# A change to a kernel

A Trainium2 kernel in raw Bass. Each change is traced through the code before it is run; then its result is given, and at the end why.

## The inputs

From the reference program:

~~~python
D_MODEL = 1024
BATCH = 1
SEQ = 512
DEPTH = 1
DEC_BATCH = 8
DEC_SEQ = 8
PAST_LEN = 4096
PAGE_SIZE = 128
MIX_WIDTH = D_MODEL
POOL_CH = MIX_WIDTH // 2
CONV_CH = MIX_WIDTH - POOL_CH
POOL_WINDOWS = (2, 4, 8, 16)
N_POOL_GROUPS = len(POOL_WINDOWS)
POOL_GROUP = POOL_CH // N_POOL_GROUPS
POOL_BUF = max(POOL_WINDOWS) - 1
CONV_TAPS = 31
CONV_BUF = CONV_TAPS - 1
IN_COLS = POOL_CH + 2 * CONV_CH
N_EXPERTS = 32
TOP_K = 4
D_FF = D_MODEL
SWIGLU_LIMIT = 7.0
SWIGLU_ALPHA = 1.702
MOE_BLOCK = 128
RMS_EPS = 1e-5
LN_EPS = 1e-5
kernel_name = "hymba_pool_conformer_moe_step"
_drawn_inputs = setup_inputs
def setup_inputs(seed: int = 0) -> dict:
    key = jax.random.key(seed)
    ks = jax.random.split(key, 24)
    f = jnp.float32
    nrm = lambda k, shape, s: jax.random.normal(k, shape, f) * s
    return {
        "x_prompt": nrm(ks[0], (BATCH, SEQ, D_MODEL), 1.0),
        "x_sample": nrm(ks[1], (DEC_BATCH, DEC_SEQ, D_MODEL), 1.0),
        "state_pool": nrm(ks[2], (DEPTH, DEC_BATCH, POOL_BUF, POOL_CH), 1.0),
        "state_conv": nrm(ks[3], (DEPTH, DEC_BATCH, CONV_BUF, CONV_CH), 0.5),
        "g_mix": 1.0 + nrm(ks[4], (DEPTH, D_MODEL), 0.1),
        "w_in": nrm(ks[5], (DEPTH, D_MODEL, IN_COLS), D_MODEL ** -0.5),
        "pool_w": nrm(ks[6], (DEPTH, N_POOL_GROUPS, POOL_GROUP, POOL_GROUP), POOL_GROUP ** -0.5),
        "pool_scale": 1.0 + nrm(ks[7], (DEPTH, POOL_CH), 0.1),
        "conv_w": nrm(ks[8], (DEPTH, CONV_TAPS, CONV_CH), CONV_TAPS ** -0.5),
        "conv_b": nrm(ks[9], (DEPTH, CONV_CH), 0.01),
        "conv_ln_g": 1.0 + nrm(ks[10], (DEPTH, CONV_CH), 0.1),
        "conv_ln_b": nrm(ks[11], (DEPTH, CONV_CH), 0.01),
        "w_out": nrm(ks[12], (DEPTH, MIX_WIDTH, D_MODEL), MIX_WIDTH ** -0.5),
        "g_moe": 1.0 + nrm(ks[13], (DEPTH, D_MODEL), 0.1),
        "w_router": nrm(ks[14], (DEPTH, D_MODEL, N_EXPERTS), D_MODEL ** -0.5),
        "b_router": nrm(ks[15], (DEPTH, N_EXPERTS), 0.01),
        "w_gate_up": nrm(ks[16], (DEPTH, N_EXPERTS, D_MODEL, 2 * D_FF), D_MODEL ** -0.5),
        "b_gate_up": nrm(ks[17], (DEPTH, N_EXPERTS, 2 * D_FF), 0.01),
        "w_down": nrm(ks[18], (DEPTH, N_EXPERTS, D_FF, D_MODEL), D_FF ** -0.5),
        "b_down": nrm(ks[19], (DEPTH, N_EXPERTS, D_MODEL), 0.01),
        "g_final": 1.0 + nrm(ks[20], (D_MODEL,), 0.1),
    }
def setup_inputs(seed=0):
    import zlib
    import numpy as np
    out = dict(_drawn_inputs(seed))
    spreads = {}
    factors = {'conv_ln_b': 2.997, 'b_gate_up': 8.0, 'b_down': 8.0, 'b_router': 2.718}
    for name, (base, spread) in spreads.items():
        noise = np.random.default_rng([zlib.crc32(name.encode()), seed]).standard_normal(out[name].shape)
        drawn = base * np.exp(spread * noise) if base else spread * noise
        out[name] = __import__('jax').numpy.asarray(drawn.astype(out[name].dtype))
    for name, factor in factors.items():
        out[name] = (out[name] * factor).astype(out[name].dtype)
    return out
~~~

## The kernel

This version passes the check below. Parts that the changes do not touch are left out, as marked.

~~~python
from contextlib import ExitStack
import concourse.bass as bass
from concourse import mybir
P = 128
F32 = mybir.dt.float32
F32R = mybir.dt.float32r
F16 = mybir.dt.float16
I32 = mybir.dt.int32
U32 = mybir.dt.uint32
ALU = mybir.AluOpType
ACT = mybir.ActivationFunctionType
AX = mybir.AxisListType
WINDOWS = (2, 4, 8, 16)
# ... lines 14 to 23 stand in the diff
                    w_gate_up, b_gate_up, w_down, b_down, g_final,
                    y_prompt, y_sample, pool_prompt, conv_prompt, pool_sample, conv_sample,
                    normed_dram, rows_dram):
    _, SEQ, D = x_prompt.shape
    NB, NT, _ = x_sample.shape
    NS = NB * NT
    T = SEQ + NS
    CH = pool_scale.shape[1]
    G = CH // P
    TAPS = conv_w.shape[1]
    PB, CB = state_pool.shape[2], state_conv.shape[2]
    E = w_router.shape[2]
    K = D // P
    FF = w_down.shape[2]
    KF = FF // P
    rows = [P] * (SEQ // P) + [NS]
    J = len(rows)
    MAX_OVER = TOP_K * T // P
    COLS = E + MAX_OVER + 2
# ... lines 43 to 56 stand in the diff
        br = sb("br", [P, E])
        vecT = sb("vecT", [P, 32])
        cwT = sb("cwT", [P, G, TAPS])
        ident = sb("ident", [P, P])
# ... lines 61 to 67 stand in the diff
        inv = sb("inv", [P, PB])
# ... lines 69 to 75 left out
        v8 = sb("v8", [P, J, 8])
        i8 = sb("i8", [P, J, 8], U32)
        idxf = sb("idxf", [P, J, TOP_K])
# ... lines 79 to 101 stand in the diff
        psu = ps[:, 6:8, :].rearrange("p b n -> p (b n)")
        psd = ps[:, 2:4, :].rearrange("p b n -> p (b n)")
        pst = ps[:, 0:2, :].rearrange("p b n -> p (b n)")
        with ExitStack() as mix:
# ... lines 106 to 108 left out
            shared = mb("shared", [P, 2, G * T])
            u_p = mb("u_p", [P, G, PB + SEQ])
            u_s = mb("u_s", [P, G, NB, PB + NT])
            glu_p = mb("glu_p", [P, G, CB + SEQ])
            glu_s = mb("glu_s", [P, G, NB, CB + NT])
# ... lines 114 to 117 left out
            xT = [mb(f"xT{i}", [P, K, P]) for i in range(2)]
            vec_rows = mb("vec_rows", [32, P])
            poolw = mb("poolw", [P, G, P])
            gmoe = mb("gmoe", [P, D])
            mixT = mb("mixT", [P, K, T])
        xnT = mixT
# ... lines 124 to 130 stand in the diff
        tails = [stage[0][:, 512:1024], stage[1][:, 0:512]]
        newest = [xT[i][:, 0:2, :].rearrange("p k t -> p (k t)").rearrange("p (c t) -> p c t", c=G) for i in range(2)]
        u_flat, z_flat = u_p[:].rearrange("p c t -> p (c t)"), shared[:, 1, :]
        pool_out = [u_flat[:, 0:D], u_flat[:, D:2 * D], z_flat[:, 0:D], z_flat[:, D:2 * D],
                    xT[0][:].rearrange("p k t -> p (k t)")]
# ... lines 136 to 154 stand in the diff
        s_pad = sem("s_pad")
        s_vec = sem("s_vec")
        s_state = sem("s_state")
        s_x = [sem(f"s_x{j}") for j in range(J)]
        s_ring = [sem(f"s_ring{n}") for n in range(RING)]
        s_win = sem("s_win")
        s_hi, s_lo = sem("s_hi"), sem("s_lo")
        s_used = sem("s_used")
        s_wout, s_gmoe, s_biasp, s_dsel = sem("s_wout"), sem("s_gmoe"), sem("s_biasp"), sem("s_dsel")
        s_x_hi, s_x_lo, s_h_hi, s_h_lo = (sem(n) for n in ("s_x_hi", "s_x_lo", "s_h_hi", "s_h_lo"))
        s_poolw, s_router, s_bias, s_gfin = sem("s_poolw"), sem("s_router"), sem("s_bias"), sem("s_gfin")
        s_tsmall, s_small = sem("s_tsmall"), sem("s_small")
        s_ss, s_rs, s_xr, s_tx, s_xnT = (sem(n) for n in ("s_ss", "s_rs", "s_xr", "s_tx", "s_xnT"))
        s_proj, s_sig, s_glu, s_u, s_convp, s_convs, s_z, s_pm, s_pool = (
            sem(n) for n in ("s_proj", "s_sig", "s_glu", "s_u", "s_convp", "s_convs", "s_z", "s_pm", "s_pool"))
        s_tail, s_tailev, s_cache, s_lnf, s_var, s_std, s_nrm, s_lnb, s_conv = (
            sem(n) for n in ("s_tail", "s_tailev", "s_cache", "s_lnf", "s_var", "s_std", "s_nrm", "s_lnb", "s_conv"))
# ... lines 172 to 177 stand in the diff
        s_xg = [sem(f"s_xg{i}") for i in range(2)]
        s_yst = [sem(f"s_yst{i}") for i in range(2)]
        s_gat = [sem(f"s_gat{i}") for i in range(J)]
        s_comb, s_ss3, s_rs3, s_fin, s_out = (sem(n) for n in ("s_comb", "s_ss3", "s_rs3", "s_fin", "s_out"))
        s_L = sem("s_L")
        s_hrst = [sem(f"s_hrst{i}") for i in range(2)]
        s_tout = [sem(f"s_tout{i}") for i in range(2)]
        s_newest = sem("s_newest")
        s_half, s_halfev = sem("s_half"), sem("s_halfev")
        s_row = sem("s_row")
# ... lines 188 to 194 stand in the diff
        def dn_chunk(i0, last=False):
            return 12 * i0 + (8 if last else 16)
# ... lines 197 to 223 stand in the diff
            sp.dma_start(br[:], b_router.to_broadcast([P, E])).then_inc(s_router, 16)
            sp.dma_start(gmoe[:], g_moe.to_broadcast([P, D])).then_inc(s_gmoe, 16)
            sp.dma_start(pool_sample[0, :, 0:PB - NT, :], state_pool[0, :, NT:, :]).then_inc(s_cache, 16)
            sp.dma_start(conv_sample[0, :, 0:CB - NT, :], state_conv[0, :, NT:, :]).then_inc(s_cache, 16)
# ... lines 228 to 236 stand in the diff
                for k in range(GU_CHUNKS):
                    load(gu_chunk(i0) + k, it, w[:, k, :], 1)
# ... lines 239 to 253 left out
            sp.wait_ge(s_down, 2 + 2 * nit)
# ... lines 255 to 262 stand in the diff
        def _(g):
            g.memset(ident[:], 0.0).then_inc(s_pad, 1)
            g.memset(before[:], 1.0).then_inc(s_pad, 1)
# ... lines 266 to 269 left out
            g.memset(L[:], 0.0).then_inc(s_pad, 1)
# ... lines 271 to 286 stand in the diff
                g.wait_ge(s_idx, n + 1)
# ... lines 288 to 312 left out
            scatter(0, nit)
# ... lines 314 to 330 stand in the diff
            act.wait_ge(s_small, 5)
# ... lines 332 to 371 left out
            act.activation(out=lnr[:, 0, :], in_=mv[:, :, 1], func=ACT.Sqrt, bias=eps[:]).then_inc(s_std, 1)
            for j in range(J):
                act.wait_ge(s_lnb, j + 1)
# ... lines 375 to 384 stand in the diff
                               bias=eps[0:r, :]).then_inc(s_ss2, 1)
                act.wait_ge(s_hr, j + 1)
                act.dma_start(normed_dram[j * P:j * P + r, :], row_buf[j % 2][0:r, :]).then_inc(s_hrst[j % 2], 16)
                for half in range(2):
                    act.wait_ge(s_rt, 2 * j + half + 1)
# ... lines 390 to 405 stand in the diff
            def h_high(i0, it):
# ... lines 407 to 411 left out
            def result(i0, it):
                act.wait_ge(s_row, i0 + 1 + 2 * it)
                act.wait_ge(s_down, i0 + 1 + 2 * it)
# ... lines 415 to 422 stand in the diff
                            h_high(i0 - 1, it)
                if i0 >= 1:
                    for m in range(DN_CHUNKS):
# ... lines 426 to 438 stand in the diff
# ... lines 439 to 446 left out
            def store(j):
                act.wait_ge(s_fin, j + 1)
                dst = y_prompt[0, j * P:(j + 1) * P, :] if j < J - 1 else y_sample.rearrange("b t d -> (b t) d")
                act.dma_start(dst, h[0:rows[j], j, :]).then_inc(s_out, 16)
            for j in range(J):
# ... lines 452 to 456 left out
                act.activation(out=ss[0:r, 1, j:j + 1], in_=ss[0:r, 0, j:j + 1], func=ACT.Sqrt, scale=1.0 / D,
                               bias=eps[0:r, :]).then_inc(s_ss3, 1)
                if j:
# ... lines 460 to 465 stand in the diff
            def link(ins):
# ... lines 467 to 474 stand in the diff
            dve.wait_ge(s_ss, J + 1)
            link(dve.reciprocal(ss[:, 2, :], ss[:, 1, :]))
# ... lines 477 to 549 left out
            for j in range(J):
# ... lines 551 to 553 left out
                dve.tensor_scalar(sig_p[j % 2][0:r, 0:CH], ps[0:r, bank, :], mv[0:r, j, 0:1], lnr[0:r, 1, j:j + 1],
                                  ALU.subtract, ALU.mult).then_inc(s_nrm, 1)
            for j in range(J):
# ... lines 557 to 562 stand in the diff
                dve.wait_ge(s_log, j + 1)
                dve.tensor_tensor(L[0:r, j, :], ps[0:r, 4, j * E:(j + 1) * E], br[0:r, :], ALU.add).then_inc(s_L, 1)
# ... lines 565 to 570 stand in the diff
                dve.wait_ge(s_op, j + 1)
# ... lines 572 to 578 left out
                dve.scalar_tensor_tensor(out=row_buf[j % 2][0:r, :], in0=h[0:r, j, :], scalar=ss[0:r, 3, j:j + 1],
# ... lines 580 to 658 stand in the diff
                    dve.wait_ge(s_xg[b], 16 * (i0 // 2) + 16 * it)
                dve.tensor_copy(idx_cur[b][:], slot_tok[:, bass.ds(i0 + 2 * it, 1)]).then_inc(s_idx, 1)
            def places(i0, it):
# ... lines 662 to 664 left out
                dve.tensor_copy(row_cur[b][:], slot_row[:, bass.ds(i0 + 2 * it, 1)]).then_inc(s_row, 1)
            def select(i0, it):
# ... lines 667 to 676 stand in the diff
                                  ALU.subtract).then_inc(s_x_lo, 1)
# ... lines 678 to 682 left out
            def swiglu(i0, it):
# ... lines 684 to 689 left out
                dve.scalar_tensor_tensor(out=up_s, in0=up_s, scalar=1.0, in1=sig_s, op0=ALU.add, op1=ALU.mult).then_inc(s_hdn, 1)
# ... lines 691 to 698 stand in the diff
                        low_part(dn_chunk(i0 - 1) + m, it)
# ... lines 700 to 703 left out
# ... lines 704 to 713 stand in the diff
# ... lines 714 to 735 left out
# ... lines 736 to 742 stand in the diff
# ... lines 743 to 762 left out
            for c in range(G):
# ... lines 764 to 767 left out
                for a in range(2):
                    last = pe.transpose(ps[:, 5 + 2 * a, c * n:(c + 1) * n], sc_rows[:, a, c * P:(c + 1) * P], ident[0:n, 0:n])
# ... lines 770 to 776 stand in the diff
                elif q < 4:
                    pe.wait_ge(s_u, 4 * (q - 1))
# ... lines 779 to 785 stand in the diff
                        last = pe.matmul(ps[:, 6 + q % 2, a * NS:(a + 1) * NS], lhsT=w[:, k, :], rhs=xnT[:, k, SEQ:T],
                                         start=k == 0, stop=k == K - 1)
# ... lines 788 to 862 left out
# ... lines 863 to 889 stand in the diff
# ... lines 890 to 901 left out
            def product(banks, hi, lo, whi, wlo, stop):
                for lhs, w in ((hi, whi), (hi, wlo), (lo, whi)):
                    for n in range(banks.shape[1]):
                        last = pe.matmul(banks[:, n, :], lhsT=lhs, rhs=w[:, n * 512:(n + 1) * 512], start=False,
                                         stop=stop and lhs is lo)
                return last
            def gate_up(i0, it):
# ... lines 909 to 913 left out
                for n in range(4):
                    pe.matmul(ps[:, 4 + n, :], lhsT=sel_cur[b][:], rhs=bias[:, n * 512:(n + 1) * 512], start=True, stop=False)
# ... lines 916 to 922 stand in the diff
            def down(i0, it, last_block=False):
# ... lines 924 to 931 left out
                for k in range(KF):
                    c = dn_chunk(i0, last_block) + k // 2
# ... lines 934 to 945 stand in the diff
# ... lines 946 to 980 left out
~~~

## The check

Each version is built for the chip and then run in the instruction-level simulator with its race detector on. The run must end, and the outputs must be finite and agree with the reference within bounds. A version can fail by a data race, a semaphore race, a deadlock, NaN or inf, wrong values, a read of memory that it has not written, or a refusal by the build. The simulator fills memory that was never written with NaN and refuses most reads of bytes that still belong to an earlier tile.

## Change 1, to the kernel above

~~~diff
--- before.py
+++ after.py
@@ -14,10 +14,10 @@
 TOP_K = 4
 RMS_EPS = 1e-5
 LN_EPS = 1e-5
-NO_ROW = 1 << 16
 LIMIT = 7.0
 ALPHA = 1.702
-RING = 4
+RING = 6
+PARTS = 4
 SLOT = 2048
 def hybrid_moe_step(nc, x_prompt, x_sample, state_pool, state_conv, g_mix, w_in, pool_w, pool_scale,
                     conv_w, conv_b, conv_ln_g, conv_ln_b, w_out, g_moe, w_router, b_router,
@@ -43,14 +43,15 @@
     GU_CHUNKS, DN_CHUNKS = K, KF // 2
     IN_CHUNKS = 6
     assert D == 1024 and CH == 512 and FF == D and SEQ == 512 and NS == 64
-    assert GU_CHUNKS % RING == 0 and DN_CHUNKS == RING
+    NEGATIVE = 2
     HALF = 4
+    EARLY = 2
     with ExitStack() as ctx:
         def sb(name, shape, dt=F32):
             return ctx.enter_context(nc.sbuf_tensor(name, shape, dt))
         def sem(name):
             return ctx.enter_context(nc.semaphore(name))
-        ring = sb("ring", [P, RING, SLOT])
+        ring = sb("ring", [P, PARTS, SLOT])
         h = sb("h", [P, J, D])
         row_buf = [sb(f"row_buf{i}", [P, D]) for i in range(2)]
         router = sb("router", [P, K, E])
@@ -61,7 +62,6 @@
         before = sb("before", [P, P], F16)
         ones = sb("ones", [P, P], F16)
         iota_s = sb("iota_s", [P, P])
-        tokid = sb("tokid", [P, J])
         base1 = sb("base1", [P, E])
         part = sb("part", [2 * E, 1])
         low = sb("low", [2 * E, 1])
@@ -79,23 +79,28 @@
         mask = sb("mask", [P, J, E], F16)
         gates = sb("gates", [P, J, TOP_K])
         gsum = sb("gsum", [P, 2, J])
-        over = sb("over", [P, 5, E])
+        over4 = sb("over4", [E, J - 1])
+        over = sb("over", [E, 1])
+        over_before = sb("over_before", [E, E + 1], F16)
+        passed = sb("passed", [P, E])
+        shift = sb("shift", [P, E])
+        moved = sb("moved", [P, J, E])
         dest = sb("dest", [P, J, E])
-        dest4 = sb("dest4", [P, J, TOP_K])
         desti = sb("desti", [P, 3, J, TOP_K], I32)
         dmod = sb("dmod", [P, 2, J, TOP_K])
-        nth = sb("nth", [P, TOP_K])
-        none = sb("none", [P, COLS])
-        tok_f = sb("tok_f", [P, COLS])
-        blk_e = sb("blk_e", [P, COLS])
+        score4 = sb("score4", [P, J, TOP_K])
+        limits = sb("limits", [E, J - 1])
+        further = sb("further", [P, E])
+        number = sb("number", [P, J, TOP_K])
+        off = sb("off", [P, COLS])
         blk_i = sb("blk_i", [1, COLS], I32)
+        cmp_sum = sb("cmp_sum", [P, COLS - E])
         selm = sb("selm", [2 * E, COLS])
         slot_tok = sb("slot_tok", [P, COLS], U32)
         slot_row = sb("slot_row", [P, COLS], U32)
         idx_cur = [sb(f"idx_cur{i}", [P, 1], U32) for i in range(2)]
         row_cur = [sb(f"row_cur{i}", [P, 1], U32) for i in range(2)]
         sel_cur = [sb(f"sel_cur{i}", [2 * E, P], F32R) for i in range(2)]
-        nit_f = sb("nit_f", [P, 2])
         nit_i = sb("nit_i", [P, 2], I32)
         ps = ctx.enter_context(nc.psum_tensor("ps", [P, 8, 512], F32))
         psg = ps[:, 4:6, :].rearrange("p b n -> p (b n)")
@@ -124,7 +129,7 @@
         yT = mixT
         conv = shared[:, 0, :].rearrange("p (c t) -> p c t", c=G)
         z = shared[:, 1, :].rearrange("p (c t) -> p c t", c=G)
-        junk = shared[:, 0, 0:D]
+        junk = [xT[i][:].rearrange("p k t -> p (k t)") for i in range(2)]
         cw_rows = stage[0][0:TAPS, CH:2 * CH]
         sp_rows = stage[0][0:NB * PB, 0:CH]
         sc_rows = stage[1][0:NB // 2 * CB, :].rearrange("p (a n) -> p a n", a=2)
@@ -136,19 +141,22 @@
         diag = row_buf[0][:, 0:J * P].rearrange("p (j t) -> p j t", j=J)
         spare = mixT[:, :, :].rearrange("p k t -> p (k t)")
         oh = spare[:, 2048:2048 + J * TOP_K * E].rearrange("p (j k e) -> p j k e", j=J, k=TOP_K)
-        cmp = spare[:, 3072:3072 + (COLS - E) * E].rearrange("p (n e) -> p n e", e=E)
-        inA = spare[:, 3840:3840 + TOP_K * P // 2].bitcast(F16).rearrange("p (k s) -> p k s", k=TOP_K)
-        inB = spare[:, 4096:4096 + TOP_K * COLS].bitcast(F16).rearrange("p (k a n) -> p k a n", k=TOP_K, a=2)
-        w_hi = sb("w_hi", [P, RING, SLOT], F32R)
-        w_lo = sb("w_lo", [P, RING, SLOT], F32R)
+        inA = spare[:, 2688:2688 + J * TOP_K * P // 2].bitcast(F16).rearrange("p (j k s) -> p j k s", j=J, k=TOP_K)
+        inB = spare[:, 3968:3968 + J * TOP_K * COLS // 2].bitcast(F16).rearrange("p (j k n) -> p j k n", j=J, k=TOP_K)
+        cmp = spare[:, 2048:2048 + (COLS - E) * E].rearrange("p (n e) -> p n e", e=E)
+        raw_gu = glu_p[:].rearrange("p c t -> p (c t)")[0:2 * E, 0:2 * FF]
+        raw_dn = glu_s[:].rearrange("p c b t -> p (c b t)")[0:2 * E, 0:D]
+        ring_more = sb("ring_more", [P, RING - PARTS, SLOT])
         swi = sb("swi", [P, 3 * FF])
+        x_hi = sb("x_hi", [P, K, P], F32R)
         bias = sb("bias", [2 * E, 2 * FF + D], F32R)
-        x_hi, x_lo = sb("x_hi", [P, K, P], F32R), sb("x_lo", [P, K, P], F32R)
+        w_hi = sb("w_hi", [P, PARTS, SLOT], F32R)
+        w_lo = sb("w_lo", [P, PARTS, SLOT], F32R)
+        x_lo = sb("x_lo", [P, K, P], F32R)
         h_hi, h_lo = sb("h_hi", [P, KF, P], F32R), sb("h_lo", [P, KF, P], F32R)
         y_sb = [sb(f"y_sb{i}", [P, D]) for i in range(2)]
         gfin = sb("gfin", [P, D])
         gate_s, up_s, sig_s = (swi[:, n * FF:(n + 1) * FF] for n in range(3))
-        bias_raw = swi[0:2 * E, :]
         gmixT = vecT[:, 0:8]
         pscale, convb, lng, lnb = (vecT[:, 16 + 4 * n:20 + 4 * n] for n in range(4))
         s_cst = sem("s_cst")
@@ -172,6 +180,7 @@
         s_op, s_h, s_ss2, s_rs2, s_hr, s_rt, s_hnT, s_log, s_mask = (
             sem(n) for n in ("s_op", "s_h", "s_ss2", "s_rs2", "s_hr", "s_rt", "s_hnT", "s_log", "s_mask"))
         s_vs, s_exp, s_rank, s_ab, s_inv, s_tab = (sem(n) for n in ("s_vs", "s_exp", "s_rank", "s_ab", "s_inv", "s_tab"))
+        s_count, s_over, s_prefix = sem("s_count"), sem("s_over"), sem("s_prefix")
         s_idx, s_sel, s_txd, s_gu, s_gs, s_free, s_act, s_hdn = (
             sem(n) for n in ("s_idx", "s_sel", "s_txd", "s_gu", "s_gs", "s_free", "s_act", "s_hdn"))
         s_thd, s_down, s_y = (sem(n) for n in ("s_thd", "s_down", "s_y"))
@@ -188,7 +197,7 @@
         s_issued = sem("s_issued")
         s_chain = sem("s_chain")
         block = ctx.enter_context(nc.Block(no_gpsimd_drain=True))
-        RING_BASE = [64, 64, 32, 32]
+        RING_BASE = [64, 64, 32, 32, 0, 0]
         PER_LOOP = 2 * (GU_CHUNKS + DN_CHUNKS)
         def gu_chunk(i0):
             return 0 if i0 == 0 else 12 * i0 - 4
@@ -197,27 +206,30 @@
         def landed(c0, it):
             return RING_BASE[c0 % RING] + 16 * (c0 // RING + 1) + 16 * PER_LOOP // RING * it
         def choices(j):
-            s = 2 * j % RING
+            s = 2 * j % PARTS
             return ring[0:rows[j], s:s + 2, :].rearrange("p s n -> p (s n)")
         def n_loops(eng):
             eng.wait_ge(s_tab, 2)
             return eng.value_load(nit_i[0:1, 1:2], min_val=E // 2 - 1, max_val=(E + MAX_OVER) // 2 - 1)
-        def chunk_view(s, a):
-            return ring[:, s, :].rearrange("p (a n) -> p a n", a=a)
+        def raw(c0):
+            s = c0 % RING
+            return ring[:, s, :] if s < PARTS else ring_more[:, s - PARTS, :]
         @block.sync
         def _(sp):
             for j in range(J):
                 src = x_prompt[0, j * P:(j + 1) * P, :] if j < J - 1 else x_sample.rearrange("b t d -> (b t) d")
                 sp.dma_start(h[0:rows[j], j, :], src).then_inc(s_x[j], 16)
+            for v, r, a in ((g_mix, 0, 8), (g_moe, 8, 8), (pool_scale, 16, 4), (conv_b, 20, 4), (conv_ln_g, 24, 4), (conv_ln_b, 28, 4)):
+                sp.dma_start(vec_rows[r:r + a, :], v[0].rearrange("(k p) -> k p", p=P)).then_inc(s_vec, 16)
             win = w_in[0].rearrange("(k p) n -> p k n", p=P)
             for q in range(IN_CHUNKS):
-                if q >= RING:
-                    sp.wait_ge(s_win, q - RING + 1)
+                if q >= PARTS:
+                    sp.wait_ge(s_win, q - PARTS + 1)
                 for a in range(2):
                     col = (2 * q + a) * P if q < G // 2 else CH + (a * G + q - G // 2) * P
-                    dst = ring[:, q % RING, a * K * P:(a + 1) * K * P].rearrange("p (k n) -> p k n", k=K)
-                    sp.dma_start(dst, win[:, :, col:col + P]).then_inc(s_ring[q % RING], 16)
-                if q == RING - 1:
+                    dst = ring[:, q % PARTS, a * K * P:(a + 1) * K * P].rearrange("p (k n) -> p k n", k=K)
+                    sp.dma_start(dst, win[:, :, col:col + P]).then_inc(s_ring[q % PARTS], 16)
+                if q == PARTS - 1:
                     sp.dma_start(poolw[:], pool_w[0].rearrange("g p n -> p g n")).then_inc(s_poolw, 16)
                     sp.dma_start(wout[:], w_out[0].rearrange("(k p) n -> p k n", p=P)).then_inc(s_wout, 16)
             sp.dma_start(router[:], w_router[0].rearrange("(k p) n -> p k n", p=P)).then_inc(s_router, 16)
@@ -228,9 +240,11 @@
             def load(c0, it, src, a):
                 if c0 >= RING:
                     sp.wait_ge(s_lo, c0 - RING + 1 + PER_LOOP * it)
+                elif c0 < PARTS:
+                    sp.wait_ge(s_win, (5, 6, 3, 4)[c0])
                 else:
-                    sp.wait_ge(s_win, (5, 6, 3, 4)[c0])
-                dst = chunk_view(c0 % RING, a) if a > 1 else ring[:, c0 % RING, :]
+                    sp.wait_ge(s_op, J)
+                dst = raw(c0).rearrange("p (a n) -> p a n", a=a) if a > 1 else raw(c0)
                 sp.dma_start(dst, src).then_inc(s_ring[c0 % RING], 16)
             def load_gu(i0, it, e):
                 w = w_gate_up[0, bass.ds(e, 1), :, :].rearrange("a (k p) n -> p (a k) n", p=P)
@@ -255,8 +269,8 @@
             sp.wait_ge(s_yst[0], 16 * (nit + 1))
             sp.wait_ge(s_yst[1], 16 * (nit + 1))
             for j in range(J):
-                if j >= RING // 2:
-                    sp.wait_ge(s_comb, TOP_K * (j - RING // 2 + 1))
+                if j >= PARTS // 2:
+                    sp.wait_ge(s_comb, TOP_K * (j - PARTS // 2 + 1))
                 sp.dma_start(choices(j), rows_dram[j * P * TOP_K:(j * P + rows[j]) * TOP_K, :].rearrange("(p k) n -> p (k n)", k=TOP_K)
                              ).then_inc(s_gat[j], 16)
         @block.gpsimd
@@ -271,16 +285,23 @@
             g.memset(eps[:], RMS_EPS).then_inc(s_pad, 1)
             g.memset(ones[:], 1.0).then_inc(s_cst, 1)
             g.iota(iota_s[:], pattern=[[1, P]], base=0, channel_multiplier=0, allow_small_or_imprecise_dtypes=True).then_inc(s_cst, 1)
-            g.iota(tokid[:], pattern=[[P, J]], base=0, channel_multiplier=1, allow_small_or_imprecise_dtypes=True).then_inc(s_cst, 1)
             g.iota(base1[:], pattern=[[P, E]], base=0, channel_multiplier=0, allow_small_or_imprecise_dtypes=True).then_inc(s_cst, 1)
             g.iota(part[:], pattern=[[0, 1]], base=0, channel_multiplier=1, allow_small_or_imprecise_dtypes=True).then_inc(s_cst, 1)
-            g.iota(nth[:], pattern=[[1, TOP_K]], base=1, channel_multiplier=0, allow_small_or_imprecise_dtypes=True).then_inc(s_cst, 1)
+            for j0, j1, off in ((0, NEGATIVE, NEGATIVE * P * TOP_K), (NEGATIVE, J, NEGATIVE * P * TOP_K - 1)):
+                g.iota(number[:, j0:j1, :], pattern=[[P * TOP_K, j1 - j0], [1, TOP_K]], base=j0 * P * TOP_K - off,
+                       channel_multiplier=TOP_K, allow_small_or_imprecise_dtypes=True).then_inc(s_cst, 1)
+            g.iota(limits[:], pattern=[[P, J - 1]], base=P, channel_multiplier=0, allow_small_or_imprecise_dtypes=True).then_inc(s_cst, 1)
+            g.iota(further[:], pattern=[[-P, E]], base=P * (E - 1), channel_multiplier=0, allow_small_or_imprecise_dtypes=True).then_inc(s_cst, 1)
             g.iota(inv[:], pattern=[[1, PB]], base=1, channel_multiplier=0, allow_small_or_imprecise_dtypes=True).then_inc(s_cst, 1)
             g.wait_ge(s_pad, 8)
             g.affine_select(out=ident[:], in_=ident[:], compare_op=ALU.not_equal, fill=1.0, base=0,
                             pattern=[[-1, P]], channel_multiplier=1).then_inc(s_cst, 1)
             g.affine_select(out=before[:], in_=before[:], compare_op=ALU.is_gt, fill=0.0, base=0,
                             pattern=[[1, P]], channel_multiplier=-1).then_inc(s_cst, 1)
+            g.dma_start(cw_rows, conv_w[0]).then_inc(s_state, 16)
+            g.dma_start(sp_rows, state_pool[0].rearrange("b r c -> (b r) c")).then_inc(s_state, 16)
+            for a in range(2):
+                g.dma_start(sc_rows[:, a, :], state_conv[0, a * NB // 2:(a + 1) * NB // 2].rearrange("b r c -> (b r) c")).then_inc(s_state, 16)
             def gather(n0, it):
                 n = n0 + 2 * it
                 b = n0 % 2
@@ -314,17 +335,10 @@
             scatter(1, nit)
         @block.scalar
         def _(act):
-            for n, (v, a) in enumerate(((g_mix, 8), (g_moe, 8), (pool_scale, 4), (conv_b, 4), (conv_ln_g, 4), (conv_ln_b, 4))):
-                r = (0, 8, 16, 20, 24, 28)[n]
-                act.dma_start(vec_rows[r:r + a, :], v[0].rearrange("(k p) -> k p", p=P)).then_inc(s_vec, 16)
-            act.dma_start(cw_rows, conv_w[0]).then_inc(s_state, 16)
-            act.dma_start(sp_rows, state_pool[0].rearrange("b r c -> (b r) c")).then_inc(s_state, 16)
-            for a in range(2):
-                act.dma_start(sc_rows[:, a, :], state_conv[0, a * NB // 2:(a + 1) * NB // 2].rearrange("b r c -> (b r) c")).then_inc(s_state, 16)
             act.wait_ge(s_pad, 8)
             for j in range(J):
                 act.wait_ge(s_x[j], 16)
-                act.activation(out=junk[0:rows[j], :], in_=h[0:rows[j], j, :], func=ACT.Square,
+                act.activation(out=junk[j % 2][0:rows[j], :], in_=h[0:rows[j], j, :], func=ACT.Square,
                                accum_out=ss[0:rows[j], 0, j:j + 1]).then_inc(s_ss, 1)
                 act.wait_ge(s_ss, j + 1)
             act.activation(out=ss[:, 1, :], in_=ss[:, 0, :], func=ACT.Sqrt, scale=1.0 / D, bias=eps[:]).then_inc(s_ss, 1)
@@ -375,10 +389,20 @@
                 for c in range(G):
                     act.activation(out=yT[:, G + c, j * P:j * P + rows[j]], in_=ps[:, 4 + j % 2, c * P:c * P + rows[j]],
                                    func=ACT.Silu, scale=lng[:, c:c + 1], bias=lnb[:, c:c + 1]).then_inc(s_conv, 1)
+            def high(c0, it):
+                act.wait_ge(s_ring[c0 % RING], landed(c0, it))
+                if c0 >= PARTS:
+                    act.wait_ge(s_used, c0 - PARTS + 1 + PER_LOOP * it)
+                act.activation(out=w_hi[:, c0 % PARTS, :], in_=raw(c0), func=ACT.Copy).then_inc(s_hi, 1)
+            for n in range(2):
+                act.wait_ge(s_tout[n], 32)
+            for a in range(2):
+                act.dma_start(raw_gu[a * E:(a + 1) * E, :], b_gate_up[0]).then_inc(s_bias, 16)
+                act.dma_start(raw_dn[a * E:(a + 1) * E, :], b_down[0]).then_inc(s_bias, 16)
             for j in range(J):
                 r = rows[j]
                 act.wait_ge(s_h, J + j + 1)
-                act.activation(out=junk[0:r, :], in_=h[0:r, j, :], func=ACT.Square,
+                act.activation(out=junk[j % 2][0:r, :], in_=h[0:r, j, :], func=ACT.Square,
                                accum_out=ss[0:r, 0, j:j + 1]).then_inc(s_ss2, 1)
                 act.wait_ge(s_ss2, 2 * j + 1)
                 act.activation(out=ss[0:r, 1, j:j + 1], in_=ss[0:r, 0, j:j + 1], func=ACT.Sqrt, scale=1.0 / D,
@@ -390,16 +414,17 @@
                     act.activation(out=xT[j % 2][:, HALF * half:HALF * half + HALF, 0:r],
                                    in_=ps[:, half, :].rearrange("p (k t) -> p k t", k=HALF)[:, :, 0:r],
                                    func=ACT.Copy).then_inc(s_hnT, 1)
-            for a in range(2):
-                act.dma_start(bias_raw[a * E:(a + 1) * E, 0:2 * FF], b_gate_up[0]).then_inc(s_bias, 16)
-                act.dma_start(bias_raw[a * E:(a + 1) * E, 2 * FF:], b_down[0]).then_inc(s_bias, 16)
+                if j == 0:
+                    act.wait_ge(s_bias, 64)
+                    act.activation(out=bias[:, 0:2 * FF], in_=raw_gu, func=ACT.Copy).then_inc(s_biasp, 1)
+                    act.activation(out=bias[:, 2 * FF:], in_=raw_dn, func=ACT.Copy).then_inc(s_biasp, 1)
+                elif j <= EARLY:
+                    high(j - 1, 0)
+            act.wait_ge(s_biasp, 3)
+            for c in range(EARLY, PARTS):
+                high(c, 0)
             act.wait_ge(s_vs, 1)
-            act.activation(out=gates[:], in_=dmod[:, 0], func=ACT.Exp).then_inc(s_exp, 1)
-            def high(c0, it):
-                act.wait_ge(s_ring[c0 % RING], landed(c0, it))
-                if c0 >= RING:
-                    act.wait_ge(s_used, c0 - RING + 1 + PER_LOOP * it)
-                act.activation(out=w_hi[:, c0 % RING, :], in_=ring[:, c0 % RING, :], func=ACT.Copy).then_inc(s_hi, 1)
+            act.activation(out=gates[:], in_=score4[:], func=ACT.Exp).then_inc(s_exp, 1)
             def x_high(i0, it):
                 act.wait_ge(s_txd, i0 + 1 + 2 * it)
                 act.activation(out=x_hi[:].rearrange("p k t -> p (k t)"), in_=pst, func=ACT.Copy).then_inc(s_x_hi, 1)
@@ -415,8 +440,9 @@
                 act.activation(out=y_sb[i0 % 2][:], in_=psd, func=ACT.Copy).then_inc(s_y, 1)
             def step(i0, it):
                 for k in range(GU_CHUNKS):
-                    high(gu_chunk(i0) + k, it)
-                    if k == RING - 1:
+                    if i0 or k >= PARTS:
+                        high(gu_chunk(i0) + k, it)
+                    if k == GU_CHUNKS // 2 - 1:
                         if i0 >= 2:
                             result(i0 - 2, it)
                         if i0 >= 1:
@@ -426,13 +452,9 @@
                         high(dn_chunk(i0 - 1) + m, it)
                 x_high(i0 + 1, it)
                 silu(i0, it)
-            act.wait_ge(s_cache, 32)
-            for n in range(2):
-                act.wait_ge(s_tout[n], 32)
-            act.wait_ge(s_bias, 64)
-            act.activation(out=bias[:], in_=bias_raw, func=ACT.Copy).then_inc(s_biasp, 1)
             x_high(0, 0)
             step(0, 0)
+            act.wait_ge(s_tab, 1)
             step(1, 0)
             nit = n_loops(act)
             with act.Fori(0, nit) as it:
@@ -460,6 +482,7 @@
                     store(j - 1)
             store(J - 1)
             act.wait_ge(s_out, 16 * J)
+            act.wait_ge(s_cache, 32)
         @block.vector
         def _(dve):
             chain = [0]
@@ -467,8 +490,12 @@
                 chain[0] += 1
                 ins.then_inc(s_chain, 1)
                 dve.wait_ge(s_chain, chain[0])
-            dve.wait_ge(s_cst, 9)
+            dve.wait_ge(s_cst, 11)
             link(dve.reciprocal(inv[:], inv[:]))
+            link(dve.tensor_scalar(low[:], part[:], float(E), float(-E), ALU.is_ge, ALU.mult))
+            link(dve.tensor_tensor(low[:], low[:], part[:], ALU.add))
+            dve.tensor_scalar(selm[:, 0:E], iota_s[0:2 * E, 0:E], low[:], None, ALU.is_equal)
+            dve.tensor_copy(blk_i[:, 0:E], iota_s[0:1, 0:E])
             dve.wait_ge(s_tsmall, 1)
             dve.tensor_copy(vecT[:], ps[:, 6, 0:32]).then_inc(s_small, 1)
             dve.wait_ge(s_small, 1)
@@ -557,6 +584,10 @@
                 r = rows[j]
                 dve.wait_ge(s_halfev, j + 1)
                 dve.tensor_tensor(h[0:r, j, :], h[0:r, j, :], pool_out[j][0:r, :], ALU.add).then_inc(s_h, 1)
+            def low_part(c0, it):
+                dve.wait_ge(s_hi, c0 + 1 + PER_LOOP * it)
+                dve.tensor_tensor(w_lo[:, c0 % PARTS, :], raw(c0), w_hi[:, c0 % PARTS, :].bitcast(F32),
+                                  ALU.subtract).then_inc(s_lo, 1)
             dve.wait_ge(s_gmoe, 16)
             def topk(j):
                 r = rows[j]
@@ -565,6 +596,11 @@
                 dve.wait_ge(s_L, j + 1)
                 link(dve.max(v8[:, j, :], L[:, j, :]))
                 link(dve.max_index(i8[:, j, :], v8[:, j, :], L[:, j, :]))
+                link(dve.tensor_copy(idxf[:, j, :], i8[:, j, 0:TOP_K]))
+                link(dve.tensor_tensor(oh[:, j], iota_s[:, 0:E].unsqueeze(1).to_broadcast([P, TOP_K, E]),
+                                       idxf[:, j, :].unsqueeze(2).to_broadcast([P, TOP_K, E]), ALU.is_equal))
+                with nc.allow_low_precision(reason="sums of at most one 1"):
+                    dve.tensor_reduce(mask[:, j, :], oh[:, j].rearrange("p k e -> p e k"), AX.X, ALU.add).then_inc(s_mask, 1)
             dve.wait_ge(s_router, 32)
             for j in range(J):
                 r, b = rows[j], 6 - 4 * (j % 2)
@@ -580,79 +616,60 @@
                                          in1=gmoe[0:r, :], op0=ALU.mult, op1=ALU.mult).then_inc(s_hr, 1)
                 if j >= 1:
                     topk(j - 1)
+                if j == 1:
+                    dve.wait_ge(s_biasp, 2)
+                    dve.tensor_tensor(bias[E:2 * E, 0:2 * FF], raw_gu[E:2 * E, :], bias[E:2 * E, 0:2 * FF].bitcast(F32), ALU.subtract)
+                    dve.tensor_tensor(bias[E:2 * E, 2 * FF:], raw_dn[E:2 * E, :], bias[E:2 * E, 2 * FF:].bitcast(F32),
+                                      ALU.subtract).then_inc(s_biasp, 1)
+                elif j >= 2 and j < 2 + EARLY:
+                    low_part(j - 2, 0)
             topk(J - 1)
-            dve.tensor_tensor(dmod[:, 0], v8[:, :, 0:TOP_K], v8[:, :, 0:1].to_broadcast([P, J, TOP_K]), ALU.subtract).then_inc(s_vs, 1)
-            link(dve.tensor_copy(idxf[:], i8[:, :, 0:TOP_K]))
-            for j in range(J):
-                last = dve.tensor_tensor(oh[:, j], iota_s[:, 0:E].unsqueeze(1).to_broadcast([P, TOP_K, E]),
-                                         idxf[:, j, :].unsqueeze(2).to_broadcast([P, TOP_K, E]), ALU.is_equal)
-            link(last)
-            with nc.allow_low_precision(reason="sums of at most one 1"):
-                for j in range(J):
-                    last = dve.tensor_reduce(mask[:, j, :], oh[:, j].rearrange("p k e -> p e k"), AX.X, ALU.add)
-                last.then_inc(s_mask, 1)
-            dve.wait_ge(s_exp, 1)
-            link(dve.tensor_reduce(gsum[:, 0, :], gates[:], AX.X, ALU.add))
-            link(dve.reciprocal(gsum[:, 1, :], gsum[:, 0, :]))
-            link(dve.tensor_tensor(gates[:], gates[:], gsum[:, 1, :].unsqueeze(2).to_broadcast([P, J, TOP_K]), ALU.mult))
+            dve.tensor_tensor(score4[:], v8[:, :, 0:TOP_K], v8[:, :, 0:1].to_broadcast([P, J, TOP_K]), ALU.subtract).then_inc(s_vs, 1)
+            dve.wait_ge(s_count, 1)
+            link(dve.tensor_tensor(over4[:], ps[0:E, 2, 0:J - 1], limits[:], ALU.is_gt))
+            link(dve.tensor_reduce(over[:], over4[:], AX.X, ALU.add))
+            dve.tensor_scalar(over_before[:], before[0:E, 0:E + 1], over[:], None, ALU.mult).then_inc(s_over, 1)
             dve.wait_ge(s_rank, 1)
-            cnt = ps[:, 5, J * E:(J + 1) * E]
-            link(dve.tensor_scalar(over[:, 0, :], cnt, float(P), None, ALU.is_gt))
-            for b in range(2, J):
-                link(dve.scalar_tensor_tensor(out=over[:, 0, :], in0=cnt, scalar=float(b * P), in1=over[:, 0, :],
-                                              op0=ALU.is_gt, op1=ALU.add))
-            link(dve.tensor_copy(over[:, 1, :], over[:, 0, :]))
-            src, sh = 1, 1
-            while sh < E:
-                dst = 3 - src
-                dve.tensor_copy(over[:, dst, 0:sh], over[:, src, 0:sh])
-                link(dve.tensor_tensor(over[:, dst, sh:], over[:, src, sh:], over[:, src, 0:E - sh], ALU.add))
-                src, sh = dst, 2 * sh
-            total = over[:, src, :]
-            link(dve.tensor_tensor(over[:, 3, :], total, over[:, 0, :], ALU.subtract))
-            link(dve.tensor_scalar(over[:, 3, :], over[:, 3, :], float(P), float(P * (E - 1)), ALU.mult, ALU.add))
-            link(dve.tensor_tensor(over[:, 4, :], over[:, 3, :], base1[:], ALU.subtract))
-            for j in range(J):
-                rank = ps[:, 5, j * E:(j + 1) * E]
-                link(dve.scalar_tensor_tensor(out=dest[:, j, :], in0=rank, scalar=float(P), in1=over[:, 4, :],
-                                              op0=ALU.is_ge, op1=ALU.mult))
-                link(dve.tensor_tensor(dest[:, j, :], dest[:, j, :], rank, ALU.add))
-                link(dve.tensor_tensor(dest[:, j, :], dest[:, j, :], base1[:], ALU.add))
-                link(dve.tensor_tensor(oh[:, j], oh[:, j], dest[:, j, :].unsqueeze(1).to_broadcast([P, TOP_K, E]), ALU.mult))
-                link(dve.tensor_reduce(dest4[:, j, :], oh[:, j], AX.X, ALU.add))
-            link(dve.tensor_copy(desti[:, 0], dest4[:]))
+            rank = ps[:, 5, 0:J * E].rearrange("p (j e) -> p j e", j=J)
+            dve.tensor_tensor(dest[:], rank, base1[:].unsqueeze(1).to_broadcast([P, J, E]), ALU.add)
+            dve.wait_ge(s_prefix, 1)
+            link(dve.scalar_tensor_tensor(out=shift[:], in0=ps[:, 3, 0:E], scalar=float(P), in1=further[:], op0=ALU.mult, op1=ALU.add))
+            link(dve.scalar_tensor_tensor(out=moved[:], in0=rank, scalar=float(P), in1=shift[:].unsqueeze(1).to_broadcast([P, J, E]),
+                                          op0=ALU.is_ge, op1=ALU.mult))
+            link(dve.tensor_tensor(dest[:], dest[:], moved[:], ALU.add))
+            link(dve.tensor_tensor(oh, oh, dest[:].unsqueeze(2).to_broadcast([P, J, TOP_K, E]), ALU.mult))
+            with nc.allow_low_precision(reason="whole numbers"):
+                link(dve.tensor_reduce(desti[:, 0], oh, AX.X, ALU.add))
             dve.tensor_scalar(desti[:, 1], desti[:, 0], 7, None, ALU.arith_shift_right)
             link(dve.tensor_scalar(desti[:, 2], desti[:, 0], P - 1, None, ALU.bitwise_and))
-            dve.tensor_copy(dmod[:, 1], desti[:, 1])
-            link(dve.tensor_copy(dmod[:, 0], desti[:, 2]))
-            for j in range(J):
-                if j:
-                    dve.wait_ge(s_inv, j)
-                dve.tensor_tensor(inA, iota_s[:].unsqueeze(1).to_broadcast([P, TOP_K, P]),
-                                  dmod[:, 0, j, :].unsqueeze(2).to_broadcast([P, TOP_K, P]), ALU.is_equal)
-                link(dve.tensor_tensor(inB[:, :, 0, :], iota_s[:, 0:COLS].unsqueeze(1).to_broadcast([P, TOP_K, COLS]),
-                                       dmod[:, 1, j, :].unsqueeze(2).to_broadcast([P, TOP_K, COLS]), ALU.is_equal))
-                link(dve.tensor_tensor(inB[:, :, 1, :], inB[:, :, 0, :], nth[:].unsqueeze(2).to_broadcast([P, TOP_K, COLS]), ALU.mult))
-                dve.tensor_scalar(inB[:, :, 0, :], inB[:, :, 0, :], tokid[:, j:j + 1], None, ALU.mult).then_inc(s_ab, 1)
-            dve.tensor_copy(blk_e[:, 0:E], iota_s[:, 0:E])
-            link(dve.tensor_tensor(cmp[:], iota_s[:, 0:COLS - E].unsqueeze(2).to_broadcast([P, COLS - E, E]),
-                                   total.unsqueeze(1).to_broadcast([P, COLS - E, E]), ALU.is_ge))
-            link(dve.tensor_reduce(blk_e[:, E:], cmp[:], AX.X, ALU.add))
-            link(dve.tensor_scalar(blk_e[:, E:], blk_e[:, E:], float(E - 1), None, ALU.min))
-            link(dve.tensor_scalar(low[:], part[:], float(E), float(-E), ALU.is_ge, ALU.mult))
-            link(dve.tensor_tensor(low[:], low[:], part[:], ALU.add))
-            link(dve.tensor_scalar(selm[:], blk_e[0:2 * E, :], low[:], None, ALU.is_equal))
-            dve.tensor_copy(blk_i[:], blk_e[0:1, :]).then_inc(s_tab, 1)
-            link(dve.tensor_scalar(nit_f[:, 0:1], total[:, E - 1:E], float(E - 1), None, ALU.add))
-            link(dve.tensor_copy(nit_i[:, 0:1], nit_f[:, 0:1]))
-            dve.tensor_scalar(nit_i[:, 1:2], nit_i[:, 0:1], 1, None, ALU.arith_shift_right).then_inc(s_tab, 1)
-            dve.wait_ge(s_inv, J)
-            choice = ps[:, 4, J * E + COLS:J * E + 2 * COLS]
-            link(dve.tensor_scalar(none[:], choice, 0.0, float(NO_ROW), ALU.is_equal, ALU.mult))
-            link(dve.tensor_tensor(tok_f[:], ps[:, 4, J * E:J * E + COLS], none[:], ALU.add))
-            link(dve.tensor_copy(slot_tok[:], tok_f[:]))
-            link(dve.tensor_scalar(tok_f[:], tok_f[:], float(TOP_K), -1.0, ALU.mult, ALU.add))
-            link(dve.tensor_tensor(slot_row[:], tok_f[:], choice, ALU.add))
+            link(dve.tensor_copy(dmod[:], desti[:, 1:3]))
+            link(dve.tensor_tensor(inB, iota_s[:, 0:COLS].unsqueeze(1).unsqueeze(1).to_broadcast([P, J, TOP_K, COLS]),
+                                   dmod[:, 0].unsqueeze(3).to_broadcast([P, J, TOP_K, COLS]), ALU.is_equal))
+            link(dve.tensor_tensor(inB, inB, number[:].unsqueeze(3).to_broadcast([P, J, TOP_K, COLS]), ALU.mult))
+            for j in range(J):
+                dve.tensor_tensor(inA[:, j], iota_s[:].unsqueeze(1).to_broadcast([P, TOP_K, P]),
+                                  dmod[:, 1, j, :].unsqueeze(2).to_broadcast([P, TOP_K, P]), ALU.is_equal).then_inc(s_ab, 1)
+            dve.tensor_copy(passed[:], ps[:, 3, 1:E + 1])
+            dve.wait_ge(s_inv, 1)
+            num = ps[:, 4, J * E:J * E + COLS]
+            link(dve.tensor_scalar(off[:], num, 0.0, float(1 << 16), ALU.is_equal, ALU.mult))
+            link(dve.scalar_tensor_tensor(out=off[:], in0=num, scalar=0.0, in1=off[:], op0=ALU.is_lt, op1=ALU.add))
+            link(dve.scalar_tensor_tensor(out=slot_row[:], in0=num, scalar=float(NEGATIVE * P * TOP_K - 1), in1=off[:],
+                                          op0=ALU.add, op1=ALU.add))
+            link(dve.tensor_scalar(slot_tok[:], slot_row[:], 2, None, ALU.logical_shift_right))
+            def tables():
+                link(dve.tensor_tensor(cmp[:], iota_s[:, 0:COLS - E].unsqueeze(2).to_broadcast([P, COLS - E, E]),
+                                       passed[:].unsqueeze(1).to_broadcast([P, COLS - E, E]), ALU.is_ge))
+                link(dve.tensor_reduce(cmp_sum[:], cmp[:], AX.X, ALU.add))
+                link(dve.tensor_scalar(cmp_sum[:], cmp_sum[:], float(E - 1), None, ALU.min))
+                dve.tensor_scalar(selm[:, E:], cmp_sum[0:2 * E, :], low[:], None, ALU.is_equal)
+                dve.tensor_copy(blk_i[:, E:], cmp_sum[0:1, :]).then_inc(s_tab, 1)
+                link(dve.tensor_scalar(nit_i[:, 0:1], passed[:, E - 1:E], float(E - 1), None, ALU.add))
+                dve.tensor_scalar(nit_i[:, 1:2], nit_i[:, 0:1], 1, None, ALU.arith_shift_right).then_inc(s_tab, 1)
+                dve.wait_ge(s_exp, 1)
+                link(dve.tensor_reduce(gsum[:, 0, :], gates[:], AX.X, ALU.add))
+                link(dve.reciprocal(gsum[:, 1, :], gsum[:, 0, :]))
+                link(dve.tensor_tensor(gates[:], gates[:], gsum[:, 1, :].unsqueeze(2).to_broadcast([P, J, TOP_K]), ALU.mult))
             def tokens(i0, it):
                 b = i0 % 2
                 if i0 >= 2:
@@ -667,10 +684,6 @@
                 if i0 >= 2:
                     dve.wait_ge(s_dsel, i0 - 1 + 2 * it)
                 dve.tensor_copy(sel_cur[i0 % 2][:], selm[:, bass.ds(i0 + 2 * it, 1)].to_broadcast([2 * E, P])).then_inc(s_sel, 1)
-            def low_part(c0, it):
-                dve.wait_ge(s_hi, c0 + 1 + PER_LOOP * it)
-                dve.tensor_tensor(w_lo[:, c0 % RING, :], ring[:, c0 % RING, :], w_hi[:, c0 % RING, :].bitcast(F32),
-                                  ALU.subtract).then_inc(s_lo, 1)
             def x_low(i0, it):
                 dve.wait_ge(s_x_hi, i0 + 1 + 2 * it)
                 dve.tensor_tensor(x_lo[:].rearrange("p k t -> p (k t)"), pst, x_hi[:].bitcast(F32).rearrange("p k t -> p (k t)"),
@@ -691,8 +704,9 @@
             def step(i0, it):
                 tokens(i0 + 2, it)
                 for k in range(GU_CHUNKS):
-                    low_part(gu_chunk(i0) + k, it)
-                    if k == RING - 1 and i0 >= 1:
+                    if i0 or k >= PARTS:
+                        low_part(gu_chunk(i0) + k, it)
+                    if k == GU_CHUNKS // 2 - 1 and i0 >= 1:
                         h_low(i0 - 1, it)
                 if i0 >= 1:
                     for m in range(DN_CHUNKS):
@@ -704,10 +718,11 @@
             tokens(0, 0)
             tokens(1, 0)
             select(0, 0)
-            dve.wait_ge(s_biasp, 1)
-            dve.tensor_tensor(bias[E:2 * E, :], bias_raw[E:2 * E, :], bias[E:2 * E, :].bitcast(F32), ALU.subtract).then_inc(s_biasp, 1)
+            for c in range(EARLY, PARTS):
+                low_part(c, 0)
             x_low(0, 0)
             step(0, 0)
+            tables()
             step(1, 0)
             nit = n_loops(dve)
             with dve.Fori(0, nit) as it:
@@ -736,7 +751,7 @@
             normed(J - 1)
         @block.tensor
         def _(pe):
-            pe.wait_ge(s_cst, 9)
+            pe.wait_ge(s_cst, 11)
             pe.wait_ge(s_vec, 16 * 6)
             pe.transpose(ps[:, 6, 0:32], vec_rows[:], ident[0:32, 0:32]).then_inc(s_tsmall, 1)
             def turn(src, r, first, ready, done):
@@ -770,7 +785,7 @@
             last.then_inc(s_tsmall, 1)
             pe.wait_ge(s_xnT, 2 * J)
             for q in range(IN_CHUNKS):
-                pe.wait_ge(s_ring[q % RING], 32 * (q // RING + 1))
+                pe.wait_ge(s_ring[q % PARTS], 32 * (q // PARTS + 1))
                 b = 2 + 2 * (q % 2)
                 if q < 2:
                     pe.wait_ge(s_small, (2, 5)[q])
@@ -779,7 +794,7 @@
                 else:
                     pe.wait_ge(s_glu, 2 * (q - 3))
                 for a in range(2):
-                    w = ring[:, q % RING, a * K * P:(a + 1) * K * P].rearrange("p (k n) -> p k n", k=K)
+                    w = ring[:, q % PARTS, a * K * P:(a + 1) * K * P].rearrange("p (k n) -> p k n", k=K)
                     for k in range(K):
                         pe.matmul(ps[:, b + a, :], lhsT=w[:, k, :], rhs=xnT[:, k, 0:SEQ], start=k == 0, stop=k == K - 1)
                     for k in range(K):
@@ -863,27 +878,33 @@
             conv_half(0)
             conv_half(1)
             pe.wait_ge(s_conv, G * J)
+            def rank(j):
+                pe.wait_ge(s_mask, j + 1)
+                for i in range(j):
+                    pe.matmul(ps[:, 5, j * E:(j + 1) * E], lhsT=ones[:], rhs=mask[:, i, :], start=i == 0, stop=False)
+                r = rows[j]
+                return pe.matmul(ps[:, 5, j * E:(j + 1) * E], lhsT=before[0:r, :], rhs=mask[0:r, j, :], start=j == 0, stop=True)
             for j in range(J):
                 logits(j)
                 if j + 2 < J:
                     conv_half(j + 2)
-            pe.wait_ge(s_mask, 1)
-            for j in range(J):
-                for i in range(j):
-                    pe.matmul(ps[:, 5, j * E:(j + 1) * E], lhsT=ones[:], rhs=mask[:, i, :], start=i == 0, stop=False)
-                r = rows[j]
-                pe.matmul(ps[:, 5, j * E:(j + 1) * E], lhsT=before[0:r, :], rhs=mask[0:r, j, :], start=j == 0, stop=True)
-            for j in range(J):
-                r = rows[j]
-                last = pe.matmul(ps[:, 5, J * E:(J + 1) * E], lhsT=ones[0:r, :], rhs=mask[0:r, j, :], start=j == 0, stop=j == J - 1)
-            last.then_inc(s_rank, 1)
+                if j >= 1:
+                    rank(j - 1)
+            pe.wait_ge(s_mask, J)
+            for j in range(J):
+                r = rows[j]
+                last = pe.matmul(ps[0:E, 2, 0:J - 1], lhsT=mask[0:r, j, :], rhs=ones[0:r, 0:J - 1], start=j == 0, stop=j == J - 1)
+            last.then_inc(s_count, 1)
+            rank(J - 1).then_inc(s_rank, 1)
+            pe.wait_ge(s_over, 1)
+            pe.matmul(ps[:, 3, 0:E + 1], lhsT=ones[0:E, :], rhs=over_before[:], start=True, stop=True).then_inc(s_prefix, 1)
             for j in range(J):
                 r = rows[j]
                 pe.wait_ge(s_ab, j + 1)
                 for k in range(TOP_K):
-                    last = pe.matmul(ps[:, 4, J * E:J * E + 2 * COLS], lhsT=inA[0:r, k, :], rhs=inB[0:r, k, :, :],
+                    last = pe.matmul(ps[:, 4, J * E:J * E + COLS], lhsT=inA[0:r, j, k, :], rhs=inB[0:r, j, k, :],
                                      start=j == 0 and k == 0, stop=j == J - 1 and k == TOP_K - 1)
-                last.then_inc(s_inv, 1)
+            last.then_inc(s_inv, 1)
             def turn_x(i0, it):
                 i, b = i0 + 2 * it, i0 % 2
                 pe.wait_ge(s_xg[b], 16 * (i0 // 2 + 1) + 16 * it)
@@ -916,7 +937,7 @@
                 for k in range(K):
                     c = gu_chunk(i0) + k
                     pe.wait_ge(s_lo, c + 1 + PER_LOOP * it)
-                    last = product(ps[:, 4:8, :], x_hi[:, k, :], x_lo[:, k, :], w_hi[:, c % RING, :], w_lo[:, c % RING, :], k == K - 1)
+                    last = product(ps[:, 4:8, :], x_hi[:, k, :], x_lo[:, k, :], w_hi[:, c % PARTS, :], w_lo[:, c % PARTS, :], k == K - 1)
                     last.then_inc(s_used if k < K - 1 else s_gu, 1)
                 pe.wait_ge(s_gu, i + 1)
                 pe.sem_inc(s_used, 1)
@@ -934,12 +955,12 @@
                     if k % 2 == 0:
                         pe.wait_ge(s_lo, c + 1 + PER_LOOP * it)
                     part_of = slice(k % 2 * D, (k % 2 + 1) * D)
-                    last = product(ps[:, 2:4, :], h_hi[:, k, :], h_lo[:, k, :], w_hi[:, c % RING, part_of], w_lo[:, c % RING, part_of], k == KF - 1)
+                    last = product(ps[:, 2:4, :], h_hi[:, k, :], h_lo[:, k, :], w_hi[:, c % PARTS, part_of], w_lo[:, c % PARTS, part_of], k == KF - 1)
                     if k % 2:
                         last.then_inc(s_used if k < KF - 1 else s_down, 1)
                 pe.wait_ge(s_down, i + 1)
                 pe.sem_inc(s_used, 1)
-            pe.wait_ge(s_biasp, 2)
+            pe.wait_ge(s_biasp, 3)
             turn_x(0, 0)
             gate_up(0, 0)
             turn_x(1, 0)
~~~

### Trace

1. Hunks in order.
- Constants: RING 4→6, PARTS=4, NEGATIVE, EARLY. `ring` keeps four slots; `ring_more` holds two.
- Tables: `over`, `over4`, `over_before`, `passed`, `number`, `limits`, `further`, `off` and others replace `nth`, `tokid`, `none`, `blk_e`.
- `junk` moves from `shared` to `xT[i]`. `inA`, `inB`, `cmp` are moved, and `raw_gu`, `raw_dn` are new views. Late buffers are reordered.
- Semaphores s_count, s_over, s_prefix; RING_BASE has six entries.
- SP: small vector loads move in; loads 4 and 5 wait on s_op. Pool: iotas, s_cst 9→11, state loads.
- ACT: `high` early, bias copies at j=0, exp later, s_tab wait before step(1).
- DVE: one-hot and mask inside `topk`, new tables, `tables()` after step(0).
- PE: per-j `rank` in bank 5, counts in bank 2, prefix in bank 3, one inverse product in bank 4.

2. Ring arithmetic. PER_LOOP = 2*(8+4) = 24, divisible by 6 and 4, so slots repeat every trip. `landed` adds 16*24//6 = 64 per trip, four loads per slot. Input chunks q=0..5 put 64 on s_ring[0] and [1], 32 on [2] and [3], 0 on [4] and [5], which is RING_BASE. Chunk 0 waits for 80, chunk 4 for 16, chunk 6 for 96. Load 6 waits s_lo>=1, after the raw read of chunk 0. `high(4)` waits s_used>=1, after the product of chunk 0. Middle trip, chunk 20 at it=3: raw slot 2, part slot 0, landed 32+64+192 = 288: two win increments, four loads and three trips of four loads agree. Closed.

3. Do the late buffers destroy live data? One allocation inside the mix stack before `shared` is unprinted. `ring_more` 16384 + `swi` 12288 + `x_hi` 4096 = 32768 bytes, exactly a [P, 8, 1024] float32 `wout`. Loads 4 and 5 wait `s_op, J`, the end of the output products. That points to `wout` first at 0..32768, though its line is left out. Then `shared` is 32768..51200, `u_p` to 59632, `u_s` to 62592, `glu_p` to 71264, `glu_s` to 76128. `bias` is 32768..45056 and `w_hi` 45056..77824.

4. With that layout, does the bias copy overlap its source? raw_gu is 62592..70784 and raw_dn 71264..75360; bias lies in `shared`. ACT reaches the copy after `s_h, J + j + 1`, so all five pool adds, which read z as pool_out[2] and [3], are done. w_hi slots 0 and 1 end at 61440, below raw_gu; only these are written early. Slots 2 and 3 overlap the raw bias, and `act.wait_ge(s_biasp, 3)` stands before them. The count is two from ACT plus one from DVE. Closed.

5. w_lo is 77824..110592; slots 0 and 1, written at j=2 and j=3, end at 94208. The declarations between `glu_s` and `xT` are left out, so whether `xT` starts above 94208 cannot be formed. Nothing printed shows an overlap. Slots 2 and 3 are written after s_inv, when PE has finished logits. If `xT` starts at 94208, mixT is 109056..127488 and cmp is 117248..119808, above x_lo (110592..114688). It overlaps h_hi and h_lo, first written in step(1). `act.wait_ge(s_tab, 1)` orders h_hi after the cmp reads; h_lo is DVE's own, in program order with linked waits between.

6. Can junk at j=2 destroy xT[0] while logits(0) reads it? ACT waits `s_h, J + 3`, which DVE gives after s_op>=3, so conv_half(2) is done. PE issues it after logits(0). The Trainium skill's TensorE page says matmuls complete in program order, so the reads are over. j=3 and j=4 go the same way. pool_out[4] in xT[0] was consumed by s_h>=J+1. The newest rows in xT: the lines that write and read them are left out; the s_tout waits now precede this.

7. `oh[:, 0]` is now written at iteration 1 while output products run. mixT rows are 576 wide. oh[:, 0] and [1] are elements 2048..2303, all in row k=3, the pool half, finished before s_halfev. oh[:, 2] is 2304..2431, k=4, tokens 0..127; oh[:, 3] tokens 128..255; oh[:, 4] tokens 256..383. These belong to conv_half(0), (1), (2). topk(2) runs at iteration 3 after s_op>=4. Closed, taking conv_half's rows as k>=4 from the `yT[:, G + c` writes.

8. Waiting cycles. At j=1 DVE gives s_h and s_hr, runs topk(0), then waits s_biasp 2 from ACT j=0, which needs s_rt from logits(0) and the four bias loads. At j=2, low_part(0) needs s_hi 1 from ACT j=1, needing logits(1), issued before rank(0)'s wait. rank(0) needs s_mask 1 from topk(0), already past. At j=3, s_hi 2 needs ACT j=2 and logits(2), which follow DVE j=2. The last, rank(4), follows topk(4). Chunks 0..3 load without s_op. No cycle.

9. `tables()` now follows step(0,0). Does anything in step 0 need s_tab? ACT and DVE call n_loops after step(1,0). select(0) and select(1) use selm columns 0 and 1, written at the start. The prologues of SP and Pool are left out; the printed wait of the gathers there is on s_idx. No printed line asks s_tab earlier.

10. Table values. over counts counts above 128, 256, 384, 512, as before. `before[0:E, 0:E+1]` holds i>p, so bank 3 columns 0..31 are exclusive sums and 1..32 inclusive, `passed`. shift = 128*prefix + 128*31 - 128*e, equal to the old over[3] - base1 form. dmod[:,0] is dest>>7 for inB and dmod[:,1] is dest&127 for inA.

11. `number`: j=0,1 give -1024..-1; j=2 starts at 1024-1023 = 1; the largest is 1280. float16 holds these exactly. Decoding: -1024 + 1023 + 1 = 0; -1 gives 1023; 1 gives 1024; empty gives 66559, and shifted by 2, 16639, far beyond 576 tokens. No collision with empty. s_cst: ones, iota_s, base1, part, two number, limits, further, inv, ident, before = 11.

12. PSUM. Rank groups in bank 5 close one after another, so the start of one clears only bits, not finished data. Counts go to bank 2 after s_mask>=J, past all output reads. DVE reads bank 5 while PE writes bank 3, then bank 3 while PE writes bank 4. The Trainium skill's PSUM page makes only equal bank and quadrant collide. gate_up(0) needs sel_cur, which DVE makes after reading bank 4. Logits in bank 4 against the L read is unchanged; s_L exists for it, its wait is left out.

13. Operands: `oh` products have three free dimensions, J, K and E, with the partition apart, fitting three-dimensional patterns. Each scalar_tensor_tensor takes one PSUM tensor. The integer reduce is inside allow_low_precision. Shifts act on integer tensors.

14. Space: late region to gfin 135168 under step 3's layout; ring, h and row_buf 61440; sum 196608. The printed small tensors come near 9 KB, giving about 205,700 bytes of about 208 KiB. Seven declarations are left out, so the exact total is open, yet no excess shows.

15. No fault follows from the printed lines. The riskiest access is the early `high`/`low_part` over mix memory; `act.wait_ge(s_biasp, 3)` closes the raw bias part, and the residue is the unseen start of xT. The forecast is a pass, with a data race the next likeliest.

Verdict before the run: it passes the check (chance of passing: 77 in 100).

### Result

The version passed the check.

## Why change 1 passed

A near version failed with a data race:

~~~text
RaceCondition: Single-core race (core 0)
WRITE(h_hi) without proper synchronization with prior op READ(mixT) which is DVE instruction #436, but this WRITE is only synchronized with DVE instructions through #432.
Prior Instruction I-3091 : DVE TensorReduce wait:S[s_chain]>=65 out=[dt.float32@cmp_sum_set:[[20, 128], [1, 20]]] in=[dt.float32@mixT_set+2048:[[4608, 128], [32, 20], [1, 32]]] op=AluOpType.add axis=AxisListType.X  update:S[s_chain]++1
Current Instruction I-793 : ACT Activation wait:S[s_thd]>=1 out=[dt.float32r@h_hi_set:[[1024, 128], [1, 1024]]] in=[dt.float32@ps_set:[[4096, 128], [1, 1024]], 0, 0.5875440658049353, 0] func=ActivationFunctionType.Copy  update:S[s_h_hi]++1
~~~

From that version to this one:

~~~diff
--- before.py
+++ after.py
@@ -455,4 +455,5 @@
             x_high(0, 0)
             step(0, 0)
+            act.wait_ge(s_tab, 1)
             step(1, 0)
             nit = n_loops(act)
~~~

The tightest place is `tables()`, which DVE now issues after `step(0, 0)`. It writes and reduces `cmp`, elements 2048 to 2687 of mixT, in bytes that `h_hi` reuses. ACT first writes `h_hi` inside `step(1, 0)`, in `h_high(0)`. Its own wait there, `S[s_thd]>=1`, reaches back only to DVE's `x_low(1, 0)`, which increments s_x_lo before `tables()` begins.

That is the near version's failure. The message has ACT writing h_hi while ordered with DVE only through #432, and the reduce of `mixT_set+2048` is #436. The two versions differ by one line, `act.wait_ge(s_tab, 1)`. The first s_tab increment sits on the copy into `blk_i[:, E:]`, which comes after `link(dve.tensor_reduce(cmp_sum[:], cmp[:], AX.X, ALU.add))`. A link waits for completion, so s_tab at 1 proves that the reads of cmp are over.

The added wait closes no cycle: what stands before that increment in `tables()` waits on s_chain alone, and the exponential that s_exp reports is issued by ACT before `x_high(0, 0)`. The deciding rule, from code and message, is that bytes read by one engine's compute and reused by another engine's need a semaphore path from the last reader to the new writer.

On a chip. No chip run of this version is shown, and a pass in the simulator leaves that open.

The trace in hindsight. The forecast was right. Step 5 decided it: it placed cmp across h_hi and named `act.wait_ge(s_tab, 1)` as the order. Step 11 is false in "the largest is 1280": the iota fills all 128 partitions, so `number` reaches 1 + 1024 + 508 + 3 = 1536. 1280 is the largest among the 64 rows used at j = 4, and both are exact in float16. The layout of steps 3 to 5, with wout first and xT at 94208, was a guess over left-out declarations. The message confirms only that h_hi shares bytes with that part of mixT. Step 7 assumed conv_half's rows, step 9 met left-out prologues, and step 14 estimated the small tensors. The pass settles in the simulator the doubt about early w_lo, and it settles the doubt about space.

To carry over. When table work that reads a scratch view is moved behind the first block of a pipeline, find the first writer of each buffer sharing those bytes and check that its waits reach the last scratch read, not only the block before it.
